# A change to a kernel

A Trainium2 kernel in raw Bass. Each change is traced through the code before it is run; then its result is given, and at the end why.

## The inputs

From the reference program:

~~~python
D_MODEL = 1024
BATCH = 1
SEQ = 512
DEPTH = 2
CHUNK = 64
N_MIXERS = 2
N_SSD_LAYERS = (DEPTH + 1) // 2
N_SWA_LAYERS = DEPTH // 2
EPS = 1e-6
D_FF = 4 * D_MODEL
SSD_HEAD_DIM = 64
SSD_INNER = (3 * D_MODEL) // 2
SSD_HEADS = SSD_INNER // SSD_HEAD_DIM
SSD_GROUPS = 4
SSD_STATE = 128
SSD_CONV = 4
SSD_GN = SSD_GROUPS * SSD_STATE
SSD_CONV_DIM = SSD_INNER + 2 * SSD_GN
SSD_IN = SSD_INNER + SSD_CONV_DIM + SSD_HEADS
SWA_HEAD_DIM = 64
SWA_Q_HEADS = D_MODEL // SWA_HEAD_DIM
SWA_KV_HEADS = 4
SWA_WINDOW = 128
SWA_WINDOW_CHUNKS = SWA_WINDOW // CHUNK
SWA_Q_WIDTH = SWA_Q_HEADS * SWA_HEAD_DIM
SWA_KV_WIDTH = SWA_KV_HEADS * SWA_HEAD_DIM
SWA_IN = SWA_Q_WIDTH + 2 * SWA_KV_WIDTH
MEM_TOKENS = 256
MEM_HEADS = 4
MEM_HEAD_DIM = 128
MEM_WIDTH = MEM_HEADS * MEM_HEAD_DIM
REL_BUCKETS = 32
REL_MAX_DIST = 128
kernel_name = "hybrid_ssd_swa_sink_memxattn_trunk"
~~~

The reference program's inputs, by name, type and shape:

~~~text
x: float32 [1, 512, 1024]
mem: float32 [1, 256, 1024]
ssd_w_in: float32 [1, 1024, 4632]
ssd_conv_w: float32 [1, 4, 2560]
ssd_conv_b: float32 [1, 2560]
ssd_dt_bias: float32 [1, 24]
ssd_A_log: float32 [1, 24]
ssd_D: float32 [1, 24]
ssd_gate_norm: float32 [1, 1536]
ssd_w_out: float32 [1, 2048, 1024]
swa_w_in: float32 [1, 1024, 2048]
swa_sinks: float32 [1, 16]
swa_w_out: float32 [1, 1536, 1024]
rel_bias: float32 [32, 16]
mem_norm: float32 [2, 1024]
w_mem_kv: float32 [2, 1024, 1024]
norm_mix_pre: float32 [2, 1024]
norm_mix_post: float32 [2, 1024]
norm_mlp_pre: float32 [2, 1024]
norm_mlp_post: float32 [2, 1024]
w_up: float32 [2, 1024, 4096]
w_down: float32 [2, 4096, 1024]
~~~

## The kernel

This version passes the check below. Parts that the changes do not touch are left out, as marked.

~~~python
import math
from contextlib import ExitStack
import numpy as np
import concourse.bass as bass
from concourse import mybir
F32 = mybir.dt.float32
F32R = mybir.dt.float32r
ALU = mybir.AluOpType
ACT = mybir.ActivationFunctionType
AX = mybir.AxisListType
P = 128
T, D, FF, M = 512, 1024, 4096, 256
KT, NT, MT = D // P, T // P, M // P
EPS = 1e-6
HD, SH, SG, SR = 64, 24, 4, 6
SI = SH * HD
# ... lines 17 to 19 left out
QH, KVH, CH = 16, 4, 64
NCH = T // CH
MH = 4
# ... lines 23 to 27 left out
B_X, N_X, G_X = 8, 8, 5
B_W0, N_W0 = 13, 13
# ... lines 30 to 39 left out
R_RAW, R_ABS, R_E, R_1E, R_LN, R_E1, R_T, R_Q, R_DT, R_DA, R_CS, R_AFT, R_TOT, R_A = range(14)
U0 = [0, 16, 24, 32, 40]
# ... lines 42 to 49 left out
def build(nc, a, out):
    ctx = ExitStack()
    with ctx:
# ... lines 53 to 58 left out
        def put(name, shape, dt=F32, off=None):
            size = int(np.prod(shape[1:])) * 4
            where = at[0] if off is None else pool + int(off * 1024)
            assert where + size <= base + ARENA, name
            if off is None:
                at[0] += (size + 31) // 32 * 32
            return nc.alloc_sbuf_tensor_at(name, shape, dt, offset=where)
# ... lines 66 to 70 left out
        memKT = [put(f"memKT{i}", [P, MH, M]) for i in range(2)]
        memV = [put(f"memV{i}", [P, MT, MH * P]) for i in range(2)]
        ident = put("ident", [P, P])
        upper = put("upper", [P, P])
        after = put("after", [P, P])
# ... lines 76 to 79 left out
        small = put("small", [P, 14, NT * SH])
# ... lines 81 to 85 left out
        rcol = put("rcol", [P, 2, NT])
        bcast = put("bcast", [P, 3, SH])
# ... lines 88 to 90 left out
        x_tok = put("x_tok", [P, NT, D], F32, 0)
# ... lines 92 to 102 left out
        sz = put("sz", [P, NT, 3, 512], F32, 0)
        sz_t = sz[:, :, :, :].rearrange("p t a n -> p t (a n)")
        xbcT = put("xbcT", [P, G_X, 4, T], F32, 24)
        xbc_t = xbcT[:, :, :, :].rearrange("p j b t -> p (j b) t")
        qmT0 = put("qmT0", [P, MH, T], F32, 24)
        mp0 = [put(f"mp0{i}", [P, 2, M], F32, 32 + 2 * i) for i in range(2)]
        mpT0 = [put(f"mpT0{i}", [P, MT, T], F32, 36 + 4 * i) for i in range(2)]
        ymhi0 = put("ymhi0", [P, MH, T], F32R, 64)
        ymlo0 = put("ymlo0", [P, MH, T], F32R, 72)
        conv = [put(f"conv{i}", [P, T], F32, 84 + 2 * i) for i in range(4)]
        tanh = [put(f"tanh{i}", [P, T], F32, 80 + 2 * i) for i in range(2)]
        dtw = put("dtw", [P, KT, SH], F32, 85)
        dthi = put("dthi", [P, KT, SH], F32R, 86)
        dtlo = put("dtlo", [P, KT, SH], F32R, 87)
        dtT = put("dtT", [SH, T], F32, 88)
        Xdt = put("Xdt", [P, SH, HD], F32, 80)
        yacc = put("yacc", [P, SH, HD], F32, 94)
        Xdec = [put(f"Xdec{i}", [P, SR, HD], F32, 100 + 1.5 * i) for i in range(2)]
        yoff = put("yoff", [P, SR, HD], F32, 103)
        ysq = put("ysq", [P, SR * HD], F32, 104.5)
# ... lines 123 to 130 stand in the diff
        outT = put("outT", [P, 2, 4, T], F32, 0)
        out_t = outT[:, :, :, :].rearrange("p j b t -> p (j b) t")
        sq = [put(f"sq{i}", [P, T], F32, 16 + 2 * i) for i in range(2)]
        ub = [put(f"ub{i}", [P, T], F32, 20 + 2 * i) for i in range(2)]
        rstd = put("rstd", [P, T], F32, 88)
        sqsum = put("sqsum", [P, T], F32, 90)
# ... lines 137 to 139 left out
        V = put("V", [P, NT, KVH * CH], F32, 8)
        V2 = put("V2", [P, NT, KVH * CH], F32, 12)
        qmT1 = put("qmT1", [P, MH, T], F32, 16)
# ... lines 143 to 146 left out
        ymhi1 = put("ymhi1", [P, MH, T], F32R, 92)
        ymlo1 = put("ymlo1", [P, MH, T], F32R, 100)
# ... lines 149 to 155 left out
        o_tok = put("o_tok", [P, NT, D], F32, 24)
        g_mem, g_mix_pre, g_mix_post, g_mlp_pre, g_mlp_post = (
            [par[:, 16 * j + 8 * i:16 * j + 8 * i + 8] for i in range(2)] for j in range(5))
        g_gate = par[:, 80:92]
        conv_w = par[:, 92:172].rearrange("p (w j b) -> p w j b", w=TAPS, b=4)
        conv_b = par[:, 172:192].rearrange("p (j b) -> p j b", b=4)
        G = [ctx.enter_context(nc.psum_tensor(f"G{i}", [P, 512], F32)) for i in range(4)]
        X = [ctx.enter_context(nc.psum_tensor(f"X{i}", [P, 512], F32)) for i in range(4)]
        Ybank, Obank, Sbank = [X[2], G[1]], [X[3], G[2]], G[0]
        raw_in = [sem(f"raw_in{i}") for i in range(2)]
        hi_done, lo_done = sem("hi_done"), sem("lo_done")
        panel_done = sem("panel_done")
# ... lines 168 to 187 left out
        z_tanh, conv_step, conv_ready, x_tanh, xbc_done = (
            sem(n) for n in ("z_tanh", "conv_step", "conv_ready", "x_tanh", "xbc_done"))
# ... lines 190 to 192 left out
        cs_mm, cs_exp = sem("cs_mm"), sem("cs_exp")
        s_tr, s_xread, s_bread, s_cb, s_cbm = (
            sem(n) for n in ("s_tr", "s_xread", "s_bread", "s_cb", "s_cbm"))
        s_in, s_seg, s_exp, s_m = sem("s_in"), sem("s_seg"), sem("s_exp"), sem("s_m")
        s_xdec, s_st, s_state, s_decayed = (
            sem(n) for n in ("s_xdec", "s_st", "s_state", "s_decayed"))
        s_off, s_y, s_yread, s_gated, s_gsq = (
            sem(n) for n in ("s_off", "s_y", "s_yread", "s_gated", "s_gsq"))
        gate_root, gate_done = sem("gate_root"), sem("gate_done")
        y_tr, y_hi, y_lo = sem("y_tr"), sem("y_hi"), sem("y_lo")
        ma_s, ma_neg, ma_exp, ma_p, ma_tr, ma_pT, ma_o, ma_hi, ma_lo = (
            sem(n) for n in ("ma_s", "ma_neg", "ma_exp", "ma_p", "ma_tr", "ma_pT", "ma_o", "ma_hi", "ma_lo"))
# ... lines 205 to 211 left out
        def group_ready(eng, n, p_end, b):
            if b < 3:
                eng.wait_ge(out_ready, 3 * n + b + 1)
            else:
                eng.wait_ge(panel_done, p_end)
        block = ctx.enter_context(nc.Block())
        @block.sync
        def _(sp):
            def load(src, blk, q):
                if not (isinstance(blk, int) and 4 * blk + q < 2):
                    sp.wait_ge(lo_done, 4 * blk + q - 1)
                sp.dma_start(raw[q % 2][:, :, :], src).then_inc(raw_in[q % 2], 16)
            def view(w, c0, groups):
                return w[:, c0:c0 + 512 * groups].rearrange("(q k p) (j n) -> q j p k n", k=2, p=P, n=512)
            sp.dma_start(mem_tok[:, :, :], a["mem"][0].rearrange("(t p) d -> p t d", p=P)).then_inc(mem_in, 16)
            v = [view(a["w_mem_kv"][i], 0, 2) for i in range(2)]
            for q in range(2):
                load(v[0][q, 0], B_MEM, q)
            sp.dma_start(x_tok[:, :, :], a["x"][0].rearrange("(t p) d -> p t d", p=P)).then_inc(x_in, 16)
            for n in range(4):
                for q in range(4):
                    if 4 * n + q >= 2:
                        load(v[n // 2][q, n % 2], B_MEM + n, q)
            v = view(a["ssd_w_in"][0], C_QM0, 1)
            for q in range(4):
                load(v[q, 0], B_Q0, q)
            v = view(a["ssd_w_in"][0], 0, G_Z)
            with sp.Fori(0, G_Z) as j:
                for q in range(4):
                    load(v[q, j], B_Z + j, q)
            v = view(a["ssd_w_in"][0], SI, G_X)
            with sp.Fori(0, G_X) as j:
                for q in range(4):
                    load(v[q, j], B_X + j, q)
# ... lines 246 to 252 stand in the diff
                for f in range(2):
                    with sp.Fori(0, 4) as j:
                        for q in range(4):
                            load(up[q, 4 * f + j], blk + 8 * f + j, q)
                    with sp.Fori(0, 2) as j:
                        for q in range(8):
                            load(down[f, q, j], blk + 8 * f + 4 + 2 * j + q // 4, q % 4)
            mlp(0, B_F0)
            v = view(a["swa_w_in"][0], QH * CH, 1)
            for q in range(4):
                load(v[q, 0], B_KV, q)
            for blk, c0 in ((B_QA, 0), (B_Q1, (QH + 2 * KVH) * CH), (B_QB, 512)):
                v = view(a["swa_w_in"][0], c0, 1)
                for q in range(4):
                    load(v[q, 0], blk, q)
            v = view(a["swa_w_out"][0], 0, 2)
            for n in range(12):
                load(v[n % 6, n // 6], B_W1 + n // 4, n % 4)
            mlp(1, B_F1)
            o = out[0].rearrange("(t p) d -> p t d", p=P)
            for x in range(KT // 2):
                cols = slice(2 * P * x, 2 * P * x + 2 * P)
                for half in range(2):
                    sp.wait_ge(o_copied[half], x + 1)
                sp.dma_start(o[:, :, cols], o_tok[:, :, cols]).then_inc(o_sent, 16)
            sp.wait_ge(o_sent, 16 * (KT // 2))
        @block.gpsimd
        def _(ps):
            ps.memset(ident[:, :], 0.0).then_inc(pool_step, 1)
            ps.memset(upper[:, :], 1.0).then_inc(pool_step, 1)
            ps.memset(after[:, :], 1.0).then_inc(pool_step, 1)
            ps.wait_ge(pool_step, 3)
            ps.affine_select(out=ident[:, :], in_=ident[:, :], compare_op=ALU.not_equal, fill=1.0,
                             base=0, pattern=[[-1, P]], channel_multiplier=1).then_inc(consts, 1)
            ps.memset(mean[:, :], 1.0 / D).then_inc(consts, 1)
            ps.affine_select(out=upper[:, :], in_=upper[:, :], compare_op=ALU.is_ge, fill=0.0,
                             base=0, pattern=[[1, P]], channel_multiplier=-1).then_inc(consts, 1)
            ps.affine_select(out=after[:, :], in_=after[:, :], compare_op=ALU.is_gt, fill=0.0,
                             base=0, pattern=[[-1, P]], channel_multiplier=1).then_inc(consts, 1)
            ps.memset(ones[:, :], 1.0).then_inc(consts, 1)
            ps.wait_ge(consts, 5)
            ps.wait_ge(dt_dve, 12)
            ps.wait_ge(cs_exp, 1)
            dA, aft, tot = (small[:, r, :].rearrange("p (t h) -> p t h", t=NT) for r in (R_DA, R_AFT, R_TOT))
            def decay(u):
                c, g = divmod(u, SG)
                gh = slice(SR * g, SR * g + SR)
                ps.wait_ge(s_state, u - SG + 1)
                ps.wait_ge(s_off, u - SG + 1)
                ps.tensor_tensor(state[:, gh, :], state[:, gh, :],
                                 tot[:, c, gh].unsqueeze(2).to_broadcast([P, SR, HD]),
                                 ALU.mult).then_inc(s_decayed, 1)
            for c in range(NT):
                for g in range(SG):
                    u = SG * c + g
                    for r in range(2):
                        h0 = SR * g + 3 * r
                        if u >= 1:
                            ps.wait_ge(s_seg, 2 * u + r - 1)
                        ps.tensor_tensor(seg_in[r][:, :, :], upper[:, :].unsqueeze(1).to_broadcast([P, 3, P]),
                                         dA[:, c, h0:h0 + 3].unsqueeze(2).to_broadcast([P, 3, P]),
                                         ALU.mult).then_inc(s_in, 1)
                    if SG < u <= SG * (NT - 1):
                        decay(u - 1)
                    if c == NT - 1:
                        continue
                    gh = slice(SR * g, SR * g + SR)
                    ps.wait_ge(s_xread, 6 * (c + 1))
                    if u >= 2:
                        ps.wait_ge(s_st, u - 1)
                    ps.tensor_tensor(Xdec[u % 2][:, :, :], Xdt[:, gh, :],
                                     aft[:, c, gh].unsqueeze(2).to_broadcast([P, SR, HD]),
                                     ALU.mult).then_inc(s_xdec, 1)
            def add_squares(m):
                for k in range(1, KT):
                    ps.wait_ge(hsq_ready, 8 * (m - 2) + k + 1)
                    if k >= 2:
                        ps.wait_ge(hsq_added, 7 * (m - 2) + k - 1)
                    ps.tensor_tensor(sqsum[:, :], sqsum[:, :], sq[k % 2][:, :], ALU.add).then_inc(hsq_added, 1)
            add_squares(2)
            add_squares(3)
            for b in (2, 3):
                ps.wait_ge(bank_free[b], N_KV + 1)
            ps.tensor_copy(V2[0:CH, :, :], V[0:CH, :, :]).then_inc(v2_done, 1)
            ps.tensor_copy(V2[CH:P, 1:NT, :], V[CH:P, 0:NT - 1, :]).then_inc(v2_done, 1)
            add_squares(4)
        @block.scalar
        def _(act):
# ... lines 341 to 351 left out
            act.dma_start(dtw[:, :, :], a["ssd_w_in"][0][:, C_DT:C_DT + SH]
                          .rearrange("(k p) n -> p k n", p=P)).then_inc(dtw_in, 16)
            for j, name in enumerate(("ssd_dt_bias", "ssd_A_log", "ssd_D")):
                act.dma_start(bcast[:, j, :], a[name].to_broadcast([P, SH])).then_inc(bc_in, 16)
            act.dma_start(sink_row[:, :], a["swa_sinks"].to_broadcast([P, QH])).then_inc(sink_in, 16)
            def hi(blk, q):
# ... lines 358 to 360 left out
                if not (isinstance(blk, int) and blk == 0):
                    act.wait_ge(panel_done, 4 * blk + q - 3)
                act.activation(whi[q][:, :, :], raw[q % 2][:, :, :], ACT.Copy).then_inc(hi_done, 1)
# ... lines 364 to 376 left out
            def u_hi(c0, dst, bufs):
                for k in range(KT):
                    act.wait_ge(u_ready, c0 + k + 1)
                    act.activation(dst[:, k, :], bufs[k % 2][:, 0:dst.shape[2]], ACT.Copy).then_inc(uhi_ready, 1)
            def root_column(n):
                act.wait_ge(cmean_ready, n + 1)
                act.activation(rcol[:, 0, :], X[0][:, 0:NT], ACT.Sqrt, bias=eps[:, 0:1]).then_inc(croot_ready, 1)
            def root_row(m):
                root_column(2 * m - 3)
                act.wait_ge(rrow_ready, 2 * m - 2)
                act.activation(rstd[:, :], X[1][:, :], ACT.Copy).then_inc(rstd_ready, 1)
            def pre_norm(m, gain):
                for k in range(KT):
                    act.wait_ge(h_ready, 8 * m + k + 1)
                    act.activation(uhi[:, k, :], hT[:, k, :], ACT.Copy, scale=gain[:, k:k + 1]).then_inc(uhi_ready, 1)
# ... lines 392 to 399 left out
            def mem_copy(i, j):
                n = 2 * i + j
                for b in range(4):
                    group_ready(act, N_MEM + n, 4 * (B_MEM + n) + 4, b)
                    dst = memKT[i][:, b, :] if j == 0 else memV[i][:, b // 2, M * (b % 2):M * (b % 2) + M]
                    act.activation(dst, G[b][:, 0:M], ACT.Copy).then_inc(bank_free[b], 1)
# ... lines 406 to 409 left out
            act.activation(rel_t[:, :], X[3][0:QH, 256:256 + REL], ACT.Copy).then_inc(rel_sb, 1)
# ... lines 411 to 426 left out
            u_hi(U0[1], uhi, ub0)
# ... lines 428 to 430 left out
            act.activation(dthi[:, :, :], dtw[:, :, :], ACT.Copy).then_inc(dthi_done, 1)
            def memory_exp(i, mp, B, n):
# ... lines 433 to 435 left out
                for t in range(2):
                    j = 2 * n + t
                    act.activation(mp[n % 2][:, t, :], B[n % 2][:, M * t:M * t + M], ACT.Exp,
                                   bias=msum[:, 1, j:j + 1], accum_out=msum[:, 2, j:j + 1]).then_inc(ma_exp, 1)
            def memory_step(i, mp, mpT, yh, B, n):
                h, tp = divmod(n, 2)
                act.wait_ge(ma_tr, 8 * i + n + 1)
                act.activation(mpT[h % 2][:, :, 256 * tp:256 * tp + 256],
                               B[2][:, :].rearrange("p (m n) -> p m n", m=MT), ACT.Copy).then_inc(ma_pT, 1)
                if n + 1 < 2 * MH:
# ... lines 446 to 448 left out
            def memory_out(i, yh, B, h):
                act.wait_ge(ma_o, 4 * i + h + 1)
                act.activation(yh[:, h, :], B[3][:, :], ACT.Copy).then_inc(ma_hi, 1)
            ahead(B_Q0)
            for b in range(4):
                group_ready(act, N_Q0, 4 * B_Q0 + 4, b)
                act.activation(qmT0[:, b, :], G[b][:, :], ACT.Copy, scale=float(P) ** -0.5).then_inc(bank_free[b], 1)
            for j in range(G_Z):
                for q in range(4):
                    ahead(B_Z + j, (q,))
                    n = 4 * j + q - 2
                    if n == -2:
                        act.wait_ge(dt_mm, 1)
                        act.activation(dtT[:, :], X[1][0:SH, :], ACT.Copy).then_inc(dt_copied, 1)
                        act.wait_ge(bc_in, 48)
                        act.activation(small[:, R_A, 0:SH], bcast[:, 1, :], ACT.Exp).then_inc(dt_act, 1)
                        act.wait_ge(dt_dve, 2)
                        act.activation(small[:, R_E, :], small[:, R_ABS, :], ACT.Exp, scale=-1.0).then_inc(dt_act, 1)
                        act.wait_ge(dt_dve, 3)
                        act.activation(small[:, R_LN, :], small[:, R_1E, :], ACT.Ln).then_inc(dt_act, 1)
                    elif n == -1:
                        memory_exp(0, mp0, X, 0)
                    elif n < 2 * MH:
                        memory_step(0, mp0, mpT0, ymhi0, X, n)
                    elif n == 2 * MH:
                        memory_out(0, ymhi0, X, MH - 1)
                for b in range(4):
                    group_ready(act, N_Z + j, 4 * (B_Z + j) + 4, b)
# ... lines 477 to 482 stand in the diff
                    act.activation(tanh[b % 2][:, :], conv[b][:, :], ACT.Tanh).then_inc(x_tanh, 1)
            def x_group(j, before):
                for q in range(4):
                    ahead(B_X + j, (q,))
                    if before and q % 2:
                        x_tanh_pair(j - 1, q - 1)
                for b in range(4):
                    group_ready(act, N_X + j, 4 * (B_X + j) + 4, b)
                    act.activation(xbcT[:, j, b, :], G[b][:, :], ACT.Copy)
                    if before:
                        act.wait_ge(xbc_done, 4 * j + b - 3)
                    act.activation(conv[b][:, :], G[b][:, :], ACT.Identity, scale=conv_w[:, TAPS - 1, j, b:b + 1],
                                   bias=conv_b[:, j, b:b + 1]).then_inc(bank_free[b], 1)
            act.wait_ge(ma_lo, MH)
            act.wait_ge(rel_out, 16)
            x_group(0, False)
            with act.Fori(1, G_X) as j:
# ... lines 500 to 508 stand in the diff
                act.activation(ysq[:, :], sz_t[:, c, 384 * g:384 * g + 384], ACT.Square,
                               accum_out=gsum[:, 0, u:u + 1]).then_inc(s_gsq, 1)
            for c in range(NT):
                act.wait_ge(s_tr, 4 * c + 4)
                if c > 0:
                    act.wait_ge(s_st, SG * c)
                act.activation(Btok[:, :, :], G[3][:, :].rearrange("p (a n) -> p a n", a=SG),
                               ACT.Copy).then_inc(s_bread, 1)
                for g in range(SG):
# ... lines 518 to 526 stand in the diff
                            act.wait_ge(s_gsq, u - 2)
                        gate_square(u - 2)
            for u in (14, 15):
                act.wait_ge(s_gsq, u)
                gate_square(u)
            act.wait_ge(s_gsq, 16)
            act.activation(gsum[:, 1, :], gsum[:, 0, :], ACT.Sqrt, bias=eps[:, 0:1],
                           scale=SG / SI).then_inc(gate_root, 1)
            act.wait_ge(rel_out, 16)
# ... lines 536 to 544 stand in the diff
                act.activation(buf, src, ACT.Square).then_inc(psq_ready, 1)
            def out_proj(n0, blk, pan, m):
                act.activation(eps[:, 4:5], eps[:, 0:1], ACT.Sqrt)
                for j in range(2):
# ... lines 549 to 554 stand in the diff
                        act.wait_ge(bank_free[b], n0 + j + 1)
                        post_square(m, 4 * j + b, sq[b % 2][:, :], outT[:, j, b, :])
            def mlp(i, n0, blk):
                def up(f, j, first=False):
                    if first:
                        ahead(blk, (1, 2))
# ... lines 561 to 567 left out
                    def hid_hi(b):
                        act.wait_ge(hidsq_done, c + b + 1)
                        act.activation(hidhi[:, j, b, :], sq[b % 2][:, :], ACT.Copy).then_inc(hhi_done, 1)
# ... lines 571 to 578 left out
                for f in range(2):
                    with act.Fori(1 - f, 4) as j:
                        up(f, j)
                    for j in range(2):
# ... lines 583 to 585 left out
                        for b in range(4):
                            if f == 0:
                                group_ready(act, n, 4 * b0 + 8, b)
                                act.activation(outT[:, j, b, :], G[b][:, :], ACT.Copy).then_inc(bank_free[b], 1)
# ... lines 590 to 592 left out
            out_proj(N_W0, B_W0, 8, 0)
# ... lines 594 to 603 left out
            for b in (2, 3):
                group_ready(act, N_KV, 4 * B_KV + 4, b)
                for t in (2 * b - 4, 2 * b - 3):
                    va = act.activation(V[:, t, :], G[b][:, 256 * (t % 2):256 * (t % 2) + 256],
                                        ACT.Copy, scale=rcol[:, 1, t:t + 1])
                va.then_inc(bank_free[b], 1)
            def w_exp(u):
                w = P if u % NCH else CH
                act.wait_ge(a_neg, u + 1)
                act.activation(satt[:, 2, 4 * u:4 * u + 4], satt[:, 4, 4 * u:4 * u + 4], ACT.Exp).then_inc(a_exp, 1)
# ... lines 614 to 617 left out
            def w_out(u):
                hf, c = divmod(u, NCH)
                act.wait_ge(a_o, u + 1)
                act.activation(y1hi[:, 4 * hf:4 * hf + 4, CH * c:CH * c + CH],
                               X[3][:, 0:256].rearrange("p (r q) -> p r q", r=4), ACT.Copy).then_inc(a_hi, 1)
            def w_step(u):
                w = P if u % NCH else CH
                act.wait_ge(a_tr, u + 1)
                act.activation(pT[u % 2][0:w, :, :, :],
                               X[2][0:w, :].rearrange("p (r s q) -> p r s q", r=4, s=2), ACT.Copy).then_inc(a_pT, 1)
# ... lines 628 to 651 left out
            for k in range(0, KT, 2):
                act.wait_ge(o_tr, k + 1)
                act.activation(o_tok[:, :, P * k:P * k + P], G[k % 4][:, :].rearrange("p (t n) -> p t n", t=NT),
                               ACT.Copy).then_inc(o_copied[0], 1)
        @block.vector
        def _(dve):
# ... lines 658 to 692 left out
            def root_diagonal(n):
                dve.wait_ge(croot_ready, n + 1)
                link(dve.reciprocal(rcol[:, 1, :], rcol[:, 0, :]))
                dve.tensor_tensor(ub[1][:, :].rearrange("p (t n) -> p t n", t=NT),
                                  ident[:, :].unsqueeze(1).to_broadcast([P, NT, P]),
                                  rcol[:, 1, :].unsqueeze(2).to_broadcast([P, NT, P]), ALU.mult).then_inc(diag_ready, 1)
            def post_norm(m, gain, gain_pre=None, blk=None):
                def u_lo(k):
                    dve.wait_ge(uhi_ready, U0[m + 2] + k + 1)
# ... lines 702 to 787 left out
            def memory_lo(i, yh, yl, B, h):
                dve.wait_ge(ma_hi, 4 * i + h + 1)
                dve.tensor_tensor(yl[:, h, :], B[3][:, :], yh[:, h, :].bitcast(F32), ALU.subtract).then_inc(ma_lo, 1)
            def memory_step(i, mp, yh, yl, B, n):
                h, tp = divmod(n, 2)
                j = 2 * n
                dve.wait_ge(ma_exp, 16 * i + 2 * n + 2)
# ... lines 795 to 797 left out
                if n + 1 < 2 * MH:
# ... lines 799 to 802 left out
            for j in range(G_Z):
                for q in range(4):
# ... lines 805 to 810 left out
                    elif n < 2 * MH:
                        memory_step(0, mp0, ymhi0, ymlo0, X, n)
                    elif n == 2 * MH:
                        memory_lo(0, ymhi0, ymlo0, X, MH - 1)
# ... lines 815 to 818 left out
            def convolve_pair(g, b0):
                for b in (b0, b0 + 1):
                    dve.wait_ge(bank_free[b], N_X + g + 1)
# ... lines 822 to 829 left out
            def silu_pair(g, b0):
                for b in (b0, b0 + 1):
                    dve.wait_ge(x_tanh, 4 * g + b + 1)
                    dve.scalar_tensor_tensor(out=xbcT[:, g, b, :], in0=tanh[b % 2][:, :], scalar=1.0,
                                             in1=conv[b][:, :], op0=ALU.add, op1=ALU.mult).then_inc(xbc_done, 1)
            ahead(B_X)
            with dve.Fori(1, G_X) as j:
                for q in range(4):
                    ahead(B_X + j, (q,))
# ... lines 839 to 841 left out
                        silu_pair(j - 1, q - 1)
            for b in (0, 2):
                convolve_pair(G_X - 1, b)
                silu_pair(G_X - 1, b)
            cs, dt = by_tile(R_CS), by_tile(R_DT)
            def masked(u):
# ... lines 848 to 856 stand in the diff
                gh = slice(SR * g, SR * g + SR)
                if c > 0:
                    dve.wait_ge(s_off, u - SG + 1)
                    dve.tensor_tensor(yoff[:, :, :], Obank[g % 2][:, 0:384].rearrange("p (h d) -> p h d", d=HD),
                                      cs[:, c, gh].unsqueeze(2).to_broadcast([P, SR, HD]), ALU.mult)
                dve.wait_ge(s_y, u + 1)
                dve.tensor_tensor(yacc[:, gh, :], Ybank[g % 2][:, 0:384].rearrange("p (h d) -> p h d", d=HD),
                                  yacc[:, gh, :], ALU.add).then_inc(s_yread, 1)
                dve.wait_ge(s_yread, u + 1)
                if c > 0:
                    link(dve.tensor_tensor(yacc[:, gh, :], yacc[:, gh, :], yoff[:, :, :], ALU.add))
                zv = sz_t[:, c, 384 * g:384 * g + 384]
                dve.scalar_tensor_tensor(out=zv, in0=yacc[:, gh, :].rearrange("p h d -> p (h d)"), scalar=0.5,
                                         in1=zv, op0=ALU.mult, op1=ALU.mult).then_inc(s_gated, 1)
                if c < NT - 1:
                    dve.wait_ge(s_st, u + 1)
                    new = Sbank[:, 0:384].rearrange("p (h d) -> p h d", d=HD)
                    if c == 0:
                        dve.tensor_copy(state[:, gh, :], new).then_inc(s_state, 1)
                    else:
                        dve.wait_ge(s_decayed, u - SG + 1)
                        dve.tensor_tensor(state[:, gh, :], new, state[:, gh, :], ALU.add).then_inc(s_state, 1)
            dve.wait_ge(cs_exp, 1)
            for c in range(NT):
                if c > 0:
                    dve.wait_ge(s_y, SG * c)
                    dve.wait_ge(s_xdec, SG * c)
                    dve.wait_ge(s_gated, SG * c)
                for j in range(3):
                    dve.wait_ge(s_tr, 4 * c + j + 1)
                    hs = slice(8 * j, 8 * j + 8)
                    xv = G[j][:, :].rearrange("p (h d) -> p h d", d=HD)
                    dve.tensor_tensor(Xdt[:, hs, :], xv, dt[:, c, hs].unsqueeze(2).to_broadcast([P, 8, HD]),
                                      ALU.mult).then_inc(s_xread, 1)
                    dve.tensor_tensor(yacc[:, hs, :], xv, bcast[:, 2, hs].unsqueeze(2).to_broadcast([P, 8, HD]),
# ... lines 892 to 894 left out
                dve.tensor_tensor(CBm[:, :, :], G[3][:, :].rearrange("p (g l) -> p g l", g=SG),
                                  upper[:, :].unsqueeze(1).to_broadcast([P, SG, P]), ALU.mult).then_inc(s_cbm, 1)
                dve.wait_ge(s_cbm, c + 1)
                masked(SG * c)
                for g in range(1, SG):
                    masked(SG * c + g)
                    finish(SG * c + g - 1)
# ... lines 902 to 914 stand in the diff
                for j in range(2):
# ... lines 916 to 921 stand in the diff
                def up(f, j, first=False):
                    if first:
                        ahead(blk, (1, 2))
                        pre_root(2 * i + 2)
                        dve.wait_ge(rstd_ready, 2 * i + 1)
                    else:
# ... lines 928 to 945 left out
                for f in range(2):
                    with dve.Fori(1 - f, 4) as j:
# ... lines 948 to 961 left out
            out_proj(B_W0, 8, 0)
# ... lines 963 to 1054 left out
            for k in range(1, KT, 2):
                dve.wait_ge(o_tr, k + 1)
                dve.tensor_copy(o_tok[:, :, P * k:P * k + P],
                                G[k % 4][:, :].rearrange("p (t n) -> p t n", t=NT)).then_inc(o_copied[1], 1)
        @block.tensor
        def _(pe):
            def gemm(n, blk, panels, form, x_wait, q0=0, after_bank=None):
                for q in range(panels):
                    s = (q0 + q) % 4
                    pe.wait_ge(lo_done, 4 * blk + q0 + q + 1)
                    x_wait(2 * q)
                    x_wait(2 * q + 1)
                    for b in range(4):
                        if q == 0 and not (isinstance(n, int) and n == 0):
                            pe.wait_ge(bank_free[b], n)
                        for k in range(2):
                            kt = 2 * q + k
                            todo = form(b, s, k, kt)
                            for x, (o, st, mv, fresh) in enumerate(todo):
                                mm = pe.matmul(o, st, mv, start=(kt == 0 and fresh),
                                               stop=(q == panels - 1 and k == 1), skip_group_check=True)
                        if b == 3:
                            mm.then_inc(panel_done, 1)
                        elif q == panels - 1:
                            mm.then_inc(out_ready, 1)
                        if after_bank is not None:
                            after_bank(q, b)
            def weights_still(x_of):
                def form(b, s, k, kt):
                    xh, xl = x_of(kt)
                    cols = slice(P * b, P * b + P)
                    o = G[b][:, 0:xh.shape[1]]
                    return [(o, whi[s][:, k, cols], xh, True), (o, whi[s][:, k, cols], xl, False),
                            (o, wlo[s][:, k, cols], xh, False)]
                return form
# ... lines 1090 to 1115 left out
            def u_of(kt):
                return uhi[:, kt, :], ulo[:, kt, :]
            def u_wait(c0):
                return lambda kt: pe.wait_ge(ulo_ready, c0 + kt + 1)
# ... lines 1120 to 1126 left out
            def mean_column(n):
                for t in range(NT):
                    mm = pe.matmul(X[0][:, t:t + 1], sqsum[:, P * t:P * t + P], mean[:, 0:1], start=True, stop=True)
                mm.then_inc(cmean_ready, 1)
# ... lines 1131 to 1139 left out
            def pre_mean(m):
                def after_bank(q, b):
# ... lines 1142 to 1150 left out
            pe.transpose(X[3][:, 0:92], par_rows[0:92, 0, :], ident[0:92, 0:92]).then_inc(par_tr, 1)
            pe.transpose(X[3][:, 128:228], par_rows[0:100, 1, :], ident[0:100, 0:100]).then_inc(par_tr, 1)
# ... lines 1153 to 1156 left out
            for j in range(4):
                for x in range(4):
                    k, t = 2 * j + x // 2, x % 2
                    tr = pe.transpose(G[j][:, P * x:P * x + P], mem_tok[:, t, P * k:P * k + P], ident[:, :])
                tr.then_inc(tr_ready, 1)
            mean_square(0, sq0, M)
            gemm(N_MEM, B_MEM, 4, weights_still(lambda kt: (mhi[0][:, kt, :], mlo[0][:, kt, :])), u_wait(0))
            pe.wait_ge(x_in, 16)
            for k in range(KT):
# ... lines 1166 to 1169 left out
                for t in range(NT):
                    tr = pe.transpose(X[1 + k % 3][:, P * t:P * t + P], x_tok[:, t, P * k:P * k + P], ident[:, :])
                tr.then_inc(tr_ready, 1)
            mean_square(1, sq0, T)
            gemm(N_MEM + 1, B_MEM + 1, 4, x_still_mem(mhi[0], mlo[0]), u_wait(0))
            gemm(N_MEM + 2, B_MEM + 2, 4, weights_still(lambda kt: (mhi[1][:, kt, :], mlo[1][:, kt, :])), u_wait(8))
            gemm(N_MEM + 3, B_MEM + 3, 4, x_still_mem(mhi[1], mlo[1]), u_wait(8))
            def memory_scores(i, q, B, n):
                h, tp = divmod(n, 2)
                if n >= 2:
                    pe.wait_ge(ma_exp, 16 * i + 2 * n - 2)
                for t in range(2):
                    rows = slice(P * (2 * tp + t), P * (2 * tp + t) + P)
                    mm = pe.matmul(B[tp][:, M * t:M * t + M], q[:, h, rows], memKT[i][:, h, :],
                                   start=True, stop=True)
                mm.then_inc(ma_s, 1)
            def memory_values(i, mpT, B, h):
                pe.wait_ge(ma_pT, 8 * i + 2 * h + 2)
                if 4 * i + h >= 1:
                    pe.wait_ge(ma_lo, 4 * i + h)
                for mt in range(MT):
                    mm = pe.matmul(B[3][:, :], memV[i][:, mt, P * h:P * h + P], mpT[h % 2][:, mt, :],
                                   start=(mt == 0), stop=(mt == MT - 1))
                mm.then_inc(ma_o, 1)
            def memory_step(i, mp, mpT, q, B, n):
                h, tp = divmod(n, 2)
                if n + 1 < 2 * MH:
# ... lines 1197 to 1200 left out
                for mt in range(MT):
                    for t in range(2):
                        tr = pe.transpose(B[2][:, 256 * mt + P * t:256 * mt + P * t + P],
                                          mp[tp][:, t, P * mt:P * mt + P], ident[:, :])
                tr.then_inc(ma_tr, 1)
                if tp == 0 and h >= 1:
                    memory_values(i, mpT, B, h - 1)
            gemm(N_Q0, B_Q0, 4, weights_still(u_of), u_wait(U0[1]))
            pe.wait_ge(dtlo_done, 1)
            pe.wait_ge(h_ready, 16)
            for k in range(KT):
                for x, (st, mv) in enumerate(((dthi, uhi), (dthi, ulo), (dtlo, uhi))):
                    mm = pe.matmul(X[1][0:SH, :], st[:, k, :], mv[:, k, :],
                                   start=(k == 0 and x == 0), stop=(k == KT - 1 and x == 2))
            mm.then_inc(dt_mm, 1)
            def z_behind(j):
                def after_bank(q, b):
                    n = 4 * j + q - 2
                    if n == -2 and b == 1:
                        pe.wait_ge(dt_copied, 1)
                        for t in range(NT):
                            tr = pe.transpose(X[1][:, SH * t:SH * t + SH], dtT[:, P * t:P * t + P],
                                              ident[0:SH, 0:SH])
                        tr.then_inc(dt_tr, 1)
# ... lines 1225 to 1227 left out
                        pe.wait_ge(dt_dve, 1)
                        memory_scores(0, qmT0, X, 0)
                    elif 0 <= n < 2 * MH and b == 1:
                        memory_step(0, mp0, mpT0, qmT0, X, n)
                    elif n == 2 * MH and b == 1:
                        memory_values(0, mpT0, X, MH - 1)
# ... lines 1234 to 1246 stand in the diff
                    if u >= 1:
                        pe.wait_ge(s_exp, 2 * u + r - 1)
                    pe.matmul(X[r][:, 0:384], after[:, :], seg_in[r][:, :, :].rearrange("p a n -> p (a n)"),
                              start=True, stop=True).then_inc(s_seg, 1)
            def unit(u):
                c, g = divmod(u, SG)
                chunk = slice(P * c, P * c + P)
                gh = slice(SR * g, SR * g + SR)
                if c < NT - 1:
                    pe.wait_ge(s_xdec, u + 1)
                    if u >= 1:
                        pe.wait_ge(s_state, u)
                    pe.matmul(Sbank[:, 0:384], Btok[:, g, :], Xdec[u % 2][:, :, :].rearrange("p h d -> p (h d)"),
                              start=True, stop=True).then_inc(s_st, 1)
                if u >= 2:
                    pe.wait_ge(s_yread, u - 1)
                if c > 0:
                    pe.wait_ge(s_state, u - SG + 1)
                    pe.matmul(Obank[g % 2][:, 0:384], xbc_t[:, 16 + g, chunk],
                              state[:, gh, :].rearrange("p h d -> p (h d)"), start=True, stop=True).then_inc(s_off, 1)
                for r in range(2):
# ... lines 1268 to 1277 stand in the diff
                for j in range(4):
                    if c == 0:
                        pe.wait_ge(bank_free[j], N_X + G_X)
                    elif j == 0:
                        pe.wait_ge(s_state, SG * c)
                        pe.wait_ge(s_yread, SG * c)
                        pe.wait_ge(s_cbm, c)
                    for x in range(4):
                        ct = 4 * j + x
                        tr = pe.transpose(G[j][:, P * x:P * x + P], xbc_t[:, ct, chunk], ident[:, :])
# ... lines 1288 to 1293 stand in the diff
                mm.then_inc(s_cb, 1)
                pe.wait_ge(s_xread, 6 * (c + 1))
                for g in range(SG):
# ... lines 1297 to 1328 stand in the diff
                for f in range(2):
                    if f == 0:
                        gemm(n0, blk, 4, weights_still(u_of), u_wait(U0[2 * i + 2]), after_bank=pre_mean(2 * i + 2))
                    with pe.Fori(1 - f, 4) as j:
                        gemm(n0 + 6 * f + j, blk + 8 * f + j, 4, weights_still(u_of), u_wait(U0[2 * i + 2]))
                    with pe.Fori(0, 2) as j:
                        gemm(n0 + 6 * f + 4 + j, blk + 8 * f + 4 + 2 * j, 8, weights_still(hid_of),
# ... lines 1336 to 1339 left out
            gemm(N_KV, B_KV, 4, keys_values, u_wait(U0[3]), after_bank=pre_mean(3))
            gemm(N_QA, B_QA, 4, weights_still(u_of), u_wait(U0[3]))
            def w_scores(u):
                hf, c = divmod(u, NCH)
# ... lines 1344 to 1346 left out
                for r in range(4):
# ... lines 1348 to 1353 left out
                    for to, n, keys in parts:
                        mm = pe.matmul(X[u % 2][:, P * r + to:P * r + to + n], st, kT[:, kv, keys],
                                       start=True, stop=True)
                mm.then_inc(a_s, 1)
            def w_values(u):
                hf, c = divmod(u, NCH)
# ... lines 1360 to 1364 left out
                for g in range(2):
                    kv = 2 * hf + g
                    for s in range(2):
                        mm = pe.matmul(X[3][CH * s:CH * s + CH, P * g:P * g + P],
                                       vals[0:w, c // 2, CH * kv:CH * kv + CH],
                                       pT[u % 2][0:w, 2 * g:2 * g + 2, s, :], start=True, stop=True)
                mm.then_inc(a_o, 1)
            def w_transposes(u):
# ... lines 1373 to 1376 left out
                for r in range(4):
                    tr = pe.transpose(X[2][0:w, P * r:P * r + P], sc[u % 2][:, r, 0:w], ident[:, :])
                tr.then_inc(a_tr, 1)
            def behind(u0):
                def after_bank(q, b):
# ... lines 1382 to 1396 left out
            gemm(N_Q1, B_Q1, 4, weights_still(u_of), u_wait(U0[3]), after_bank=behind(-1))
            gemm(N_QB, B_QB, 4, weights_still(u_of), u_wait(U0[3]), after_bank=behind(3))
# ... lines 1399 to 1412 left out
            pe.wait_ge(ma_lo, 2 * MH)
# ... lines 1414 to 1417 left out
            def y1_wait(kt):
                if kt < 8:
                    pe.wait_ge(a_lo, 2 * NCH)
                else:
                    pe.wait_ge(ma_lo, 4 + kt - 7)
            for j in range(2):
                gemm(N_W1 + j, B_W1 + j, 6, weights_still(y1_of), y1_wait, q0=2 * j)
# ... lines 1425 to 1427 left out
            for k in range(KT):
# ... lines 1429 to 1431 left out
                for t in range(NT):
                    tr = pe.transpose(G[k % 4][:, P * t:P * t + P], hT[:, k, P * t:P * t + P], ident[:, :])
                tr.then_inc(o_tr, 1)
# ... lines 1435 to 1450 left out
~~~

## The check

Each version is built for the chip and then run in the instruction-level simulator with its race detector on. The run must end, and the outputs must be finite and agree with the reference within bounds. A version can fail by a data race, a semaphore race, a deadlock, NaN or inf, wrong values, a read of memory that it has not written, or a refusal by the build. The simulator fills memory that was never written with NaN and refuses most reads of bytes that still belong to an earlier tile.

## Change 1, to the kernel above

~~~diff
--- before.py
+++ after.py
@@ -123,8 +123,8 @@
         state = put("state", [P, SH, HD], F32, 106)
         Btok = put("Btok", [P, SG, P], F32, 112)
         CBm = put("CBm", [P, SG, P], F32, 114)
-        Eseg = [put(f"Eseg{i}", [P, 3, P], F32, 116 + 1.5 * i) for i in range(2)]
-        Mseg = [put(f"Mseg{i}", [P, 3, P], F32, 119 + 1.5 * i) for i in range(2)]
+        Eseg = [put(f"Eseg{i}", [P, 3, P], F32, (86, 87.5, 116, 117.5)[i]) for i in range(4)]
+        Mseg = [put(f"Mseg{i}", [P, 3, P], F32, (89, 90.5, 119, 120.5)[i]) for i in range(4)]
         seg_in = [put(f"seg_in{i}", [P, 3, P], F32, 122 + 1.5 * i) for i in range(2)]
         y0hi = put("y0hi", [P, 12, T], F32R, 24)
         y0lo = put("y0lo", [P, 12, T], F32R, 94)
@@ -246,7 +246,7 @@
             v = view(a["ssd_w_out"][0], 0, 2)
             with sp.Fori(0, 2) as j:
                 for q in range(8):
-                    load(v[q, j], B_W0 + 2 * j + q // 4, q % 4)
+                    load(v[(q + 6) % 8, j], B_W0 + 2 * j + q // 4, q % 4)
             def mlp(i, blk):
                 up = view(a["w_up"][i], 0, 8)
                 down = a["w_down"][i].rearrange("(f q k p) (j n) -> f q j p k n", f=2, q=8, k=2, n=512)
@@ -477,6 +477,9 @@
                     if b >= 2 or j >= 1:
                         act.wait_ge(bank_free[(b + 2) % 4], N_Z + j + b // 2)
                     act.activation(tanh[b % 2][:, :], G[b][:, :], ACT.Tanh, scale=0.5).then_inc(z_tanh, 1)
+            act.wait_ge(cs_mm, 3)
+            act.activation(small[:, R_CS:R_TOT + 1, :],
+                           X[1][:, 0:3 * NT * SH].rearrange("p (a n) -> p a n", a=3), ACT.Exp).then_inc(cs_exp, 1)
             def x_tanh_pair(g, b0):
                 for b in (b0, b0 + 1):
                     act.wait_ge(conv_ready, 4 * g + b + 1)
@@ -500,9 +503,6 @@
                 x_group(j, True)
             x_tanh_pair(G_X - 1, 0)
             x_tanh_pair(G_X - 1, 2)
-            act.wait_ge(cs_mm, 3)
-            act.activation(small[:, R_CS:R_TOT + 1, :],
-                           X[1][:, 0:3 * NT * SH].rearrange("p (a n) -> p a n", a=3), ACT.Exp).then_inc(cs_exp, 1)
             def gate_square(u):
                 c, g = divmod(u, SG)
                 act.wait_ge(s_gated, u + 1)
@@ -518,9 +518,10 @@
                     u = SG * c + g
                     for r in range(2):
                         act.wait_ge(s_seg, 2 * u + r + 1)
-                        if u >= 1:
-                            act.wait_ge(s_m, 2 * u + r - 1)
-                        act.activation(Eseg[r][:, :, :], X[r][:, 0:384].rearrange("p (a n) -> p a n", a=3),
+                        e = 2 * (u % 2) + r
+                        if u >= 2:
+                            act.wait_ge(s_m, 2 * u + r - 3)
+                        act.activation(Eseg[e][:, :, :], X[r][:, 0:384].rearrange("p (a n) -> p a n", a=3),
                                        ACT.Exp).then_inc(s_exp, 1)
                     if u >= 2:
                         if u >= 3:
@@ -536,9 +537,9 @@
             rowsv = skew[:, CH - 1:CH - 1 + CH * (REL - 1)].rearrange("(r s) (q n) -> s q r n", s=2, n=REL - 1)
             for s in range(2):
                 act.dma_start(bias[CH * s:CH * s + CH, :, :], rowsv[s][:, :, 0:P]).then_inc(bias_in, 16)
-            for f in range(12):
+            def y0_hi(f):
                 act.wait_ge(y_tr, f + 1)
-                act.activation(y0hi[:, f, :], X[f % 2][:, :], ACT.Copy, scale=g_gate[:, f:f + 1]).then_inc(y_hi, 1)
+                act.activation(y0hi[:, f, :], X[f % 4][:, :], ACT.Copy, scale=g_gate[:, f:f + 1]).then_inc(y_hi, 1)
             def post_square(m, k, buf, src):
                 if k >= 2:
                     act.wait_ge(psq_added, 8 * m + k - 1)
@@ -549,6 +550,9 @@
                     for q in range(pan):
                         x = pan * j + q
                         ahead(blk + x // 4, (x % 4,))
+                        if m == 0 and j == 0 and q < 6:
+                            y0_hi(2 * q)
+                            y0_hi(2 * q + 1)
                     for b in range(4):
                         group_ready(act, n0 + j, 4 * blk + pan * (j + 1), b)
                         act.activation(outT[:, j, b, :], G[b][:, :], ACT.Copy).then_inc(bank_free[b], 1)
@@ -848,9 +852,10 @@
                 g = u % SG
                 for r in range(2):
                     dve.wait_ge(s_exp, 2 * u + r + 1)
-                    if u >= 1:
-                        dve.wait_ge(s_y, u)
-                    dve.tensor_tensor(Mseg[r][:, :, :], Eseg[r][:, :, :],
+                    e = 2 * (u % 2) + r
+                    if u >= 2:
+                        dve.wait_ge(s_y, u - 1)
+                    dve.tensor_tensor(Mseg[e][:, :, :], Eseg[e][:, :, :],
                                       CBm[:, g:g + 1, :].to_broadcast([P, 3, P]), ALU.mult).then_inc(s_m, 1)
             def finish(u):
                 c, g = divmod(u, SG)
@@ -902,13 +907,13 @@
                 finish(SG * c + SG - 1)
             dve.wait_ge(gate_root, 1)
             link(dve.reciprocal(gsum[:, 1, :], gsum[:, 1, :]))
-            for u in range(4 * SG):
-                c, g = divmod(u, SG)
+            for g, c in np.ndindex(SG, NT):
+                u = SG * c + g
                 zv = sz_t[:, c, 384 * g:384 * g + 384]
                 dve.tensor_scalar(zv, zv, gsum[:, 1, u:u + 1], None, ALU.mult).then_inc(gate_done, 1)
-            for f in range(12):
+            def y0_lo(f):
                 dve.wait_ge(y_hi, f + 1)
-                dve.scalar_tensor_tensor(out=y0lo[:, f, :], in0=X[f % 2][:, :], scalar=g_gate[:, f:f + 1],
+                dve.scalar_tensor_tensor(out=y0lo[:, f, :], in0=X[f % 4][:, :], scalar=g_gate[:, f:f + 1],
                                          in1=y0hi[:, f, :].bitcast(F32), op0=ALU.mult,
                                          op1=ALU.subtract).then_inc(y_lo, 1)
             def out_proj(blk, pan, m):
@@ -916,6 +921,9 @@
                     for q in range(pan):
                         x = pan * j + q
                         ahead(blk + x // 4, (x % 4,))
+                        if m == 0 and j == 0 and q < 6:
+                            y0_lo(2 * q)
+                            y0_lo(2 * q + 1)
                     for b in range(4):
                         post_add(m, 4 * j + b)
             def mlp(i, n0, blk):
@@ -1234,13 +1242,14 @@
                 return after_bank
             for j in range(G_Z):
                 gemm(N_Z + j, B_Z + j, 4, x_still(uhi, ulo), u_wait(U0[1]), after_bank=z_behind(j))
-            with pe.Fori(0, G_X) as j:
-                gemm(N_X + j, B_X + j, 4, weights_still(u_of), u_wait(U0[1]))
             pe.wait_ge(consts, 5)
             pe.wait_ge(dt_dve, 12)
+            pe.wait_ge(ma_exp, 4 * MH)
             for x, st in enumerate((upper, after, ones)):
                 pe.matmul(X[1][:, NT * SH * x:NT * SH * (x + 1)], st[:, :], small[:, R_DA, :],
                           start=True, stop=True).then_inc(cs_mm, 1)
+            with pe.Fori(0, G_X) as j:
+                gemm(N_X + j, B_X + j, 4, weights_still(u_of), u_wait(U0[1]))
             def segments(u):
                 for r in range(2):
                     pe.wait_ge(s_in, 2 * u + r + 1)
@@ -1268,10 +1277,10 @@
                     pe.wait_ge(s_m, 2 * u + r + 1)
                     for x in range(3):
                         h = 3 * r + x
-                        mm = pe.matmul(Ybank[g % 2][:, HD * h:HD * h + HD], Mseg[r][:, x, :], Xdt[:, SR * g + h, :],
+                        mm = pe.matmul(Ybank[g % 2][:, HD * h:HD * h + HD], Mseg[2 * (u % 2) + r][:, x, :], Xdt[:, SR * g + h, :],
                                        start=True, stop=True)
                 mm.then_inc(s_y, 1)
-            pe.wait_ge(xbc_done, 20)
+            pe.wait_ge(xbc_done, 16)
             pe.wait_ge(cs_exp, 1)
             for c in range(NT):
                 chunk = slice(P * c, P * c + P)
@@ -1288,6 +1297,7 @@
                     tr.then_inc(s_tr, 1)
                 segments(SG * c)
                 pe.wait_ge(s_bread, c + 1)
+                pe.wait_ge(xbc_done, 20)
                 for g in range(SG):
                     mm = pe.matmul(G[3][:, P * g:P * g + P], xbc_t[:, 12 + g, chunk], xbc_t[:, 16 + g, chunk],
                                    start=True, stop=True)
@@ -1297,32 +1307,33 @@
                     if g + 1 < SG:
                         segments(SG * c + g + 1)
                     unit(SG * c + g)
-            pe.wait_ge(s_exp, 32)
-            pe.wait_ge(s_yread, 16)
-            for f in range(12):
+            def y0_tile(f):
                 if f == 0:
-                    pe.wait_ge(gate_done, 16)
-                    pe.wait_ge(ma_exp, 16)
-                if f >= 2:
-                    pe.wait_ge(y_lo, f - 1)
+                    pe.wait_ge(s_exp, 32)
+                pe.wait_ge(gate_done, 4 * (f // 3) + 4)
+                if f >= 4:
+                    pe.wait_ge(y_lo, f - 3)
                 for t in range(NT):
-                    tr = pe.transpose(X[f % 2][:, P * t:P * t + P], sz_t[:, t, P * f:P * f + P], ident[:, :])
+                    tr = pe.transpose(X[f % 4][:, P * t:P * t + P], sz_t[:, t, P * f:P * f + P], ident[:, :])
                 tr.then_inc(y_tr, 1)
             def y0_of(kt):
-                if kt < 12:
-                    return y0hi[:, kt, :], y0lo[:, kt, :]
-                return ymhi0[:, kt - 12, :], ymlo0[:, kt - 12, :]
+                if kt < 4:
+                    return ymhi0[:, kt, :], ymlo0[:, kt, :]
+                return y0hi[:, kt - 4, :], y0lo[:, kt - 4, :]
             def y0_wait(kt):
-                if kt < 12:
-                    pe.wait_ge(y_lo, kt + 1)
+                if kt < 4:
+                    pe.wait_ge(ma_lo, kt + 1)
                 else:
-                    pe.wait_ge(ma_lo, kt - 11)
+                    pe.wait_ge(y_lo, kt - 3)
+            def y0_behind(q, b):
+                if q < 6 and b >= 2:
+                    y0_tile(2 * q + b - 2)
+            pe.wait_ge(s_yread, 16)
+            pe.wait_ge(s_state, 12)
+            pe.wait_ge(s_cbm, 4)
             for j in range(2):
-                if j == 0:
-                    pe.wait_ge(s_yread, 16)
-                    pe.wait_ge(s_state, 12)
-                    pe.wait_ge(s_cbm, 4)
-                gemm(N_W0 + j, B_W0 + 2 * j, 8, weights_still(y0_of), y0_wait)
+                gemm(N_W0 + j, B_W0 + 2 * j, 8, weights_still(y0_of), y0_wait,
+                     after_bank=y0_behind if j == 0 else None)
             def mlp(i, n0, blk):
                 def hid_of(kt):
                     return hidhi[:, kt // 4, kt % 4, :], hidlo[:, kt // 4, kt % 4, :]
~~~

### Trace

1. The hunks, in order.
- Eseg and Mseg grow to four tiles each. Eseg0/1 are at 86 and 87.5, Mseg0/1 at 89 and 90.5, and the other two of each keep the old places.
- The W0 loads rotate to `v[(q + 6) % 8, j]`.
- ACT computes `cs_exp` after the z groups instead of after the x groups.
- ACT's and DVE's scan use index `e = 2*(u%2)+r`, with looser `s_m` and `s_y` waits.
- y0_hi and y0_lo become functions called inside out_proj, on banks X[f % 4].
- DVE's gating loop runs g-major.
- PE issues the cs matmuls before the X gemms, with a `ma_exp` wait. The `xbc_done` wait drops from 20 to 16, and a wait for 20 is added after `segments`.
- y0 transposes run behind gemm W0, and y0_of and y0_wait are renumbered.

2. W0 rotation. Panel q=0 loads row panel 6, which holds k-tiles 12 and 13. `y0_of(0)` returns ymhi0[0], the old partner of tile 12. Panel 1 holds 14 and 15 with ymhi0[2..3]. Panel 2 holds rows 0 and 1 with y0hi[0..1], and panel 7 holds 10 and 11 with y0hi[10..11]. The sums keep the same terms.

3. Could the W0 pipeline deadlock? Tiles 0 and 1 are issued in panel 0 and needed in panel 2 (`y_lo` 1, 2). ACT and DVE reach y0_hi/y0_lo(0) after `ahead` for x=0. The body of `ahead` is left out, but `hi` waits `panel_done >= 4*blk+q-3`, so converting the next block's panel 0 needs only panel 0 done. Tile 4 in panel 2 waits `y_lo` 1 and tile 6 in panel 3 waits `y_lo` 3. Tiles 10 and 11 come in panel 5 and are used in panel 7. No cycle appears.

4. Banks for the y0 tiles. X[0] and X[1] are covered by `s_exp` 32. X[2] and X[3] were Ybank and Obank. DVE reads Obank before it increments `s_yread`, and PE waits for 16. G[0..3] are covered by `s_state` 12, `s_yread` 16 and `s_cbm` 4. Closed.

5. Gating order. `np.ndindex(SG, NT)` gives g outer, so group g is complete at `gate_done` 4g+4. Tile f lies in columns 384*(f//3) and up, and waits `4*(f//3)+4`. outT (0..16 KiB) overwrites sz only after panel 7's `out_ready`, by which time all the transposes have been issued and, matmuls completing in order, finished. Closed.

6. cs matmuls on X[1]. Memory steps n=0..7 give `ma_exp` 16, which is the new wait, so ACT's reads of X[1] are finished. PE's scan waits `cs_exp` 1 before it writes X[1] again. The producers of `dt_dve` 4..12 are left out. Every printed DVE line from the X loop on lacks them, so they come earlier. The bank is sound.

7. Who else waits on `cs_exp`? GpSimd does: `ps.wait_ge(cs_exp, 1)`, then for u=0, r=0 and 1 it writes seg_in[r] with no further wait. These tiles are at 122..125 KiB. Formerly `cs_exp` came after `x_tanh_pair(G_X - 1, 2)`, so the X gemms were finished. Now PE can be in `gemm(N_X + j, ...)`, reading uhi and ulo (32 KiB together). Is 122..125 free then?
- The `put` of uhi and ulo is left out. Live then are sz 0..24, xbcT 24..64, ymhi0/ymlo0 64..80 and tanh/conv 80..92.
- Outside the pool, raw is 8, whi/wlo 32, memKT/memV 16 and hT 16 KiB, plus small and the constants, about 80 KiB. The pool reaches 125, giving 205, and the Trainium skill gives about 208 usable.
- So uhi and ulo very likely lie within 92 to about 126, which covers seg_in. This is inference, not a printed line.

8. Is there a fault on printed lines alone? Conv tiles: conv1 86..88, conv2 88..90, conv3 90..92. Eseg0 is 86..87.5 and Eseg1 87.5..89, so Eseg1 covers part of conv1 and the first half of conv2. Formerly Eseg was at 116 and touched no conv tile. DVE's `silu_pair(4, 2)` reads conv[2] for group 4, completing as `xbc_done` 19, and conv[3] as 20.

9. ACT's path to Eseg1 at u=0. After `x_tanh_pair(4, 2)` it waits `s_tr` 4, writes Btok, waits `s_seg` 1 and 2, and then exponentiates into Eseg[0] and Eseg[1], with no `s_m` wait for u<2.
- PE's side: `xbc_done` 16, `cs_exp` 1, `bank_free[j]` 13 (ACT's own copies), four transposes, then `segments(0)`, which waits only `s_in` 1 and 2 and raises `s_seg`.
- `pe.wait_ge(xbc_done, 20)` stands after `segments(SG * c)`, so it does not precede `s_seg` 2.
- GpSimd's `s_in` depends only on `cs_exp`, now early.

10. Could ACT's earlier waits order it? `x_tanh_pair` itself waits only for `conv_ready`. A tanh buffer reuse for b=3 would need only b=1 consumed, `xbc_done` 18. Even so, silu b=2 reads conv[2] at 88..90 and finishes as 19. It starts only after `x_tanh` 19, which ACT itself raises just before moving on. No printed semaphore orders that DVE read before ACT's write of 88..89. ACT and DVE are separate engines that order only through semaphores.

11. Mseg0/1 over conv2/3 are written by DVE, in its own stream after silu and behind `s_exp` from ACT; this is weaker than step 9. The Eseg rotation is consistent: at u=2, r=0 ACT waits `s_m` 1, which is DVE's read of Eseg[0] at u=0. Mseg at u=2 waits `s_y` 1. Both close.

12. The `xbc_done` 16 wait covers the transposes: ct 0..15 are groups 0..3. The C tiles 16..19 are read after 20. Closed.

13. Weighing. Two unordered accesses stand: ACT's Eseg[1] write against DVE's conv[2] read, on printed offsets and waits, and GpSimd's seg_in write against PE's likely uhi/ulo reads during the X gemms. The second would come earlier. A race detector should report either, before values are compared. The forecast is a data race.

Verdict before the run: it fails with a data race (chance of passing: 6 in 100).

### Result

The version failed with a data race.

~~~text
RaceCondition: Single-core race (core 0)
READ(ulo_79) without proper synchronization with prior op WRITE(seg_in0_132) which is Pool instruction #14, but this READ is only synchronized with Pool instructions through #13.
Prior Instruction I-940 :  PL TensorTensor wait:S[cs_exp]>=1 out=[dt.float32@seg_in0_132_set:[[384, 128], [1, 384]]] in=[dt.float32@upper_65_set:[[128, 128], [0, 3], [1, 128]], dt.float32@small_70_set+864:[[1344, 128], [1, 3], [0, 128]]] op=AluOpType.mult  update:S[s_in]++1
Current Instruction I-6613 :  PE Matmult out=[dt.float32@G0_set:[[512, 128], [1, 512]]] in=[dt.float32r@ulo_79_set+3072:[[4096, 128], [1, 512]], dt.float32r@whi3_54_set:[[1024, 128], [1, 128]]] start_tensor_calc=False stop_tensor_calc=False tile_size=(128, 128) tile_position=(0, 0) 
  F
~~~

## Trying a fix

Step 7 found this: Pool #14, I-940, writes `seg_in0` after `cs_exp` 1 while PE's I-6613 reads `ulo`. Pool needs the last X gemm finished: `bank_free[3]` 13. Steps 8 to 10's separate Eseg/conv race needs `xbc_done` 20 on ACT; segments may still run earlier.

~~~diff
--- before.py
+++ after.py
@@ -294,4 +294,5 @@
             ps.wait_ge(dt_dve, 12)
             ps.wait_ge(cs_exp, 1)
+            ps.wait_ge(bank_free[3], N_X + G_X)
             dA, aft, tot = (small[:, r, :].rearrange("p (t h) -> p t h", t=NT) for r in (R_DA, R_AFT, R_TOT))
             def decay(u):
@@ -522,4 +523,6 @@
                         if u >= 2:
                             act.wait_ge(s_m, 2 * u + r - 3)
+                        else:
+                            act.wait_ge(xbc_done, 20)
                         act.activation(Eseg[e][:, :, :], X[r][:, 0:384].rearrange("p (a n) -> p a n", a=3),
                                        ACT.Exp).then_inc(s_exp, 1)
~~~

ACT raises `bank_free[3]` to 13 only after the last group's `panel_done`, so every PE read of `ulo` precedes `seg_in`. `xbc_done` 20 puts all conv reads before Eseg writes. Neither wait closes a cycle: the last X group needs nothing that Pool issues after its new wait, and nothing from the scan. The W0 panel order and reused tiles recount correctly. The remaining risk is an overlap or a count on left-out lines that the first race hid. Chance of passing: 83 in 100.

The patched version failed with a data race.

~~~text
RaceCondition: Single-core race (core 0)
WRITE(Xdt_115) without proper synchronization with prior op READ(tanh0_109) which is DVE instruction #264, but this WRITE is only synchronized with DVE instructions through #263.
Prior Instruction I-3674 : DVE TensorScalarPtr wait:S[x_tanh]>=19 out=[dt.float32@xbcT_97_set+9216:[[10240, 128], [1, 512]]] in=[dt.float32@tanh0_109_set:[[512, 128], [1, 512]], 1, dt.float32@conv2_107_set:[[512, 128], [1, 512]]] op0=AluOpType.add reverse0=False op1=AluOpType.mult reverse1=False apply_transpose=False is_tensor_scalar_addr=False is_scalar_tensor_tensor=True is_tensor_tensor_scan=False negate_second_output=False  update:S[xbc_done]++1
[cut]
~~~

### A second try, on top of the first

The first race is gone; its patch held and another race shows, which it had hidden. DVE #264, I-3674, waits `x_tanh` 19: `silu_pair(4, 2)` with b=2 reads `tanh0` at 80..82 KiB and raises `xbc_done` to 19. DVE's later write of `Xdt`, at 80..86, is ordered only through #263; the message is cut before the writing instruction. It waits `s_tr`, raised by PE transposes that formerly followed `xbc_done` 20. The change lowered that wait to 16, so the path no longer covers the last silu reads, and program order on DVE is not accepted. DVE needs `xbc_done` 20 before the scan. There it also covers `tanh1`, and the `conv` reads under `Mseg0` and `Mseg1`, while PE keeps its early transposes.

~~~diff
--- before.py
+++ after.py
@@ -886,4 +886,5 @@
                         dve.tensor_tensor(state[:, gh, :], new, state[:, gh, :], ALU.add).then_inc(s_state, 1)
             dve.wait_ge(cs_exp, 1)
+            dve.wait_ge(xbc_done, 20)
             for c in range(NT):
                 if c > 0:
~~~

All twenty `xbc_done` increments come from DVE instructions issued before this wait, and none of them needs the scan, so it cannot deadlock. After it every silu read is finished before `Xdt`, `yacc` or `Mseg` is written. ACT and Pool already have their waits. The Mseg rotation, the four X banks and the rotated W0 panels recount correctly. A further same-engine overlap on left-out lines remains the main risk. Chance of passing: 84 in 100.

The patched version passed the check.

With the three added waits the check finds no race; the patched version was not run on a chip. The patch removes both reported races by ordering each reuse after its last reader, and the early cs matmuls and PE's transposes after `xbc_done` 16 stay. It gives up a little overlap: `Eseg[0]`, at 86..87.5 over `conv1`, needs only `xbc_done` 18. The first try said that ACT needs `xbc_done` 20, but for the `conv` tiles `Eseg[1]`, at 87.5..89 over `conv1` and `conv2`, needs only 19, and the tiles of u=1 touch no `conv` tile. No run tested ACT's wait alone.

## Why change 1 failed

Engines are ordered only by semaphores; this is the rule of the Trainium skill's architecture page. GpSimd's wait on `cs_exp` used to imply that the X gemms had finished, and for u=0 nothing else holds the write. The write can come before a read by PE that still needs the old bytes, so a chip could multiply by overwritten `ulo` data (not run).

For `Xdt`, the check wants a semaphore path on one engine too; PE's `xbc_done` 20 before `s_tr` used to supply it. Both accesses are DVE's own, a read followed by a write, and no run shows that a chip would meet this fault; DVE's added wait is shown only to satisfy the check.

The trace in hindsight. The forecast was right. Step 7 decided it. It placed `uhi` and `ulo` by inference from a left-out `put`; the message settles this for `ulo`, and for `uhi` it stays open. One count is wrong: step 9 says "four transposes" before `segments(0)`, but the loops over `j` and `x` issue sixteen, with one `s_tr` increment per four. Its conclusion does not depend on that count.

Step 6 rested on left-out `dt_dve` lines, and step 3 touched a left-out body. The fault of steps 8 to 10 was named by no message; the patched version orders it with `act.wait_ge(xbc_done, 20)` at u=0 and u=1.

The trace did not look at DVE's `Xdt` at 80..86 over `tanh` and `conv[0]`. Step 12 closed the lowered wait after looking only at what PE reads, and step 11 leaned on DVE's own stream. The first try missed this as well, and its run failed there; with `dve.wait_ge(xbc_done, 20)` the patched version passed.

To carry over. When a semaphore's producer moves earlier past a block of work, or a wait on it is lowered, list every engine that was ordered through it, the producer's own later writes included, and check whether the buffers it then writes share bytes with anything still being read or written, because the old position or count may have been their only ordering.
